# A change to a kernel

A Trainium2 kernel in raw Bass. Each change is traced through the code before it is run; then its result is given, and at the end why.

## The inputs

From the reference program:

~~~python
D_MODEL = 1024
BATCH = 1
SEQ = 256
DEPTH = 1
D_MIX = D_MODEL
D_CONV = D_MIX // 2
D_RET = D_MIX - D_CONV
N_RET_HEADS = 4
RET_HEAD_DIM = D_RET // N_RET_HEADS
CONV_WIDTH = 31
CHUNK = 128
D_FF = ((8 * D_MODEL // 3 + 255) // 256) * 256
D_PLE = 256
ROPE_BASE = 10000.0
EPS = 1e-6
D_IN = 2 * D_CONV + 4 * D_RET
DEPTH_2 = 2
GRID_W = 64
CTX_LEN = 256
N_MIXERS = 2
HEAD_DIM = 64
DA_HEADS = D_MODEL // (2 * HEAD_DIM)
NA_HEADS = D_MODEL // HEAD_DIM
NA_WIN_ROWS = 8
NA_WIN_COLS = 16
D_FF_2 = ((8 * D_MODEL + 3 * 256 - 1) // (3 * 256)) * 256
ROPE_THETA = 10000.0
Q_BLOCK = 128
_drawn_inputs = setup_inputs
def setup_inputs(seed=0):
    out = dict(first_inputs(seed))
    for name, value in second_inputs(seed + 1).items():
        if name != "x":
            out[name + "_2"] = value
    return out
def setup_inputs(seed=0):
    import zlib
    import numpy as np
    out = dict(_drawn_inputs(seed))
    spreads = {}
    factors = {'mix_pre_norm': 4.377,
     'conv_dw_b': 4.599,
     'conv_ln_w': 8.0,
     'conv_ln_b': 8.0,
     'mix_post_norm': 7.416,
     'ffn_pre_norm': 7.502,
     'ffn_post_norm': 8.0,
     'ple_post_norm': 8.0,
     'ada_b_2': 4.408,
     'norm_mix_2': 8.0,
     'norm_ffn_2': 5.067,
     'da_lambda_q1_2': 7.526,
     'da_lambda_k1_2': 8.0,
     'da_subln_2': 8.0,
     'na_rpb_2': 200.0,
     'norm_final_2': 23.274}
    for name, (base, spread) in spreads.items():
        noise = np.random.default_rng([zlib.crc32(name.encode()), seed]).standard_normal(out[name].shape)
        drawn = base * np.exp(spread * noise) if base else spread * noise
        out[name] = __import__('jax').numpy.asarray(drawn.astype(out[name].dtype))
    for name, factor in factors.items():
        out[name] = (out[name] * factor).astype(out[name].dtype)
    return out
~~~

## The kernel

This version passes the check below. Parts that the changes do not touch are left out, as marked.

~~~python
from contextlib import ExitStack
import numpy as np
import concourse.bass as bass
from concourse import mybir
F32 = mybir.dt.float32
F32R = mybir.dt.float32r
BF16 = mybir.dt.bfloat16
ALU = mybir.AluOpType
ACT = mybir.ActivationFunctionType
AX_X = mybir.AxisListType.X
P = 128
D = 1024
KT = D // P
SEQ = 256
NT = 2 * SEQ
FF = 2816
FT = FF // P
EPS = 1e-6
HALF = 4
SLOTS = 4
CONV_W = 31
CONV_T = 4
RET_H = 4
DA_H = 8
NA_H = 16
LAM_INIT = 0.2
NEG = -1.0e37
PHASES = [("in_u", 4), ("in_f", 6), ("in_v", 2), ("out", 4), ("pp", 1), ("gu", 22), ("dn", 12), ("pg", 4)]
for _l in range(2):
    PHASES += [(f"q{_l}", 4), (f"k{_l}", 4), (f"v{_l}", 4), (f"wo{_l}", 4), (f"gu{_l}", 22), (f"dn{_l}", 12)]
class Phase:
    def __init__(self, name, step0, steps, pair0):
        self.name, self.step0, self.steps, self.pair0 = name, step0, steps, pair0
        self.per_pair = 3 if name.startswith("dn") else 1
        self.body = 1 if name == "pp" else 2 * self.per_pair
        self.iters = steps // self.body
        self.pairs = 0 if name == "pp" else steps // self.per_pair
def plan():
    out, step, pair = {}, 0, 0
    for name, steps in PHASES:
        out[name] = ph = Phase(name, step, steps, pair)
        step += steps
        pair += ph.pairs
    return out, step
PH, STEPS = plan()
UNITS = 2 * STEPS
PP0 = 2 * PH["pp"].step0
PP_ROW = 2 * PH["pg"].step0 - 2
PP_BANKS = (0, 1, 0, 7)
RET_BANKS = (0, 1, 0, 1)
Q0, QP0 = 2 * PH["q0"].step0, PH["q0"].pair0
V1 = 2 * PH["v1"].step0
CHUNKS, CHUNK = 4, 6
WOVEN = CHUNK * (CHUNKS - 1)
ATT0 = 3 * DA_H
AHEAD = 4
def chunk_unit(n):
    j, m, half = n // CHUNK, n % CHUNK // 2, n % 2
    return Q0 + 8 * m + 2 * j + half
def set_of(w):
    return 1 if w >= WOVEN and w % 2 else 0
CTX_TILES = (range(0, 3), range(3, 6), range(6, KT))
XL_COUNT = {"m0": 6 * KT, "f0": 8 * KT, "m1": 10 * KT, "f1": 11 * KT}
SPREAD = ["pre1", "post1", "fpre1", "fpost1", "ple1", "m0", "f0", "m1", "f1", "final"]
SUMMED = {"post1": "out", "fpost1": "dn", "ple1": "pg", "f0": "wo0", "m1": "dn0", "f1": "wo1", "final": "dn1"}
NORMS = ["pre1", "c0", "post1", "fpre1", "fpost1", "ple1", "m0", "f0", "m1", "f1", "final"]
PCOLS = [("mix_pre", KT), ("mix_post", KT), ("ffn_pre", KT), ("ffn_post", KT), ("ple_post", KT), ("final", KT),
         ("n_mix", 2 * KT), ("n_ffn", 2 * KT), ("ada_b", 96), ("conv_w", CONV_T * CONV_W), ("conv_b", CONV_T),
         ("ln_w", CONV_T), ("ln_b", CONV_T), ("subln", 1), ("lam", 256)]
PAT = {}
_at = 0
for _n, _w in PCOLS:
    PAT[_n] = (_at, _w)
    _at += _w
NPAR = _at
ADA_UNITS = 6 * D // P
ADA_SLOTS = 4
GU_LOOP = 7
ADA_WOVEN = {"out": (1, 2, 0, 2), "gu": (1, 2, 2, 2 * GU_LOOP), "gx": (3, 4, 2 + 2 * GU_LOOP, 3 * (PH["gu"].iters - GU_LOOP))}
# ... lines 80 to 86 stand in the diff
    ADA_WOVEN[_n] = (_per, _slots, _at, _per * PH[_n].pairs)
    _at += _per * PH[_n].pairs
ADA_EARLY = ADA_WOVEN["gu0"][2]
assert _at == 2 * ADA_UNITS and ADA_EARLY == 5 * KT
def ada_row(a):
    return a + (0 if a < 2 * KT or a >= 5 * KT else KT if a < 4 * KT else -2 * KT)
def section(l, part):
    return KT * ([0, 1, 4, 2, 3, 5][part] if l == 0 else part)
def last_tenant(name, s):
    last = None
    for other, (_, slots, a0, units) in ADA_WOVEN.items():
        if other == name:
            return last
        if s < slots:
            last = max(a for a in range(a0, a0 + units) if (a - a0) % slots == s)
def slot_tenants(name, s):
    n = 0
    for other, (_, slots, _, units) in ADA_WOVEN.items():
        if other == name:
            return n
        n += units // slots if s < slots else 0
def build(nc, wall, wada, cond, xin, pin, par, tab, tab_ret, tab_rope, tab_mask, rpb, out):
    with ExitStack() as ctx:
        sems = {}
        def S(name):
            if name not in sems:
                sems[name] = ctx.enter_context(nc.semaphore(name))
            return sems[name]
        base = nc.sbuf_base
        base = (base + 31) // 32 * 32
        limit = nc.sbuf_usable_end
        arena_bytes = (limit - base) // 32 * 32
        ctx.enter_context(nc.sbuf_tensor("arena", [P, arena_bytes // 4], F32))
        cursor = [base]
        def at(name, shape, offset, dt=F32):
            size = 4 * int(np.prod(shape[1:]))
            assert offset + size <= base + arena_bytes, (name, offset + size - base - arena_bytes)
            return nc.alloc_sbuf_tensor_at(name, shape, dt, offset=offset)
        def sb(name, shape, dt=F32):
            o = cursor[0]
            cursor[0] = (o + 4 * int(np.prod(shape[1:])) + 31) // 32 * 32
            return at(name, shape, o, dt)
        class Region:
            def __init__(self, offset, size):
                self.o, self.end = offset, offset + size
            def take(self, name, shape, dt=F32):
                o = self.o
                self.o = (o + 4 * int(np.prod(shape[1:])) + 31) // 32 * 32
                assert self.o <= self.end, (name, self.o - self.end)
                return at(name, shape, o, dt)
        h = sb("h", [P, KT, NT])
        xs_at = cursor[0]
        xhl = sb("xhl", [P, 2, KT, NT], F32R)
        xh, xl = xhl[:, 0, :, :], xhl[:, 1, :, :]
        y = sb("y", [P, KT, NT])
        y_at = cursor[0] - 4 * KT * NT
        raw = sb("raw", [P, SLOTS, HALF, 256])
        wh = sb("wh", [P, SLOTS, HALF, 256], F32R)
        wl = sb("wl", [P, SLOTS, HALF, 256], F32R)
        rstd_at = cursor[0]
        rstd = sb("rstd", [P, SEQ])
        rcol = sb("rcol", [P, NT // P])
        ones = sb("ones", [P, P])
        ident = sb("ident", [P, P])
        mod = sb("mod", [P, 2, 48, 2])
        gsc = sb("gsc", [P, 2, 2, KT, 2])
        lam4 = sb("lam4", [P, 8])
        eps = sb("eps", [P, 1])
        idle = sb("idle", [P, 1])
        led = sb("led", [P, 2, 2])
        big_at = cursor[0]
        BIG = 4 * FT * NT * 2
        assert big_at + BIG <= base + arena_bytes, big_at + BIG - base - arena_bytes
        prm_at = (big_at + BIG + 31) // 32 * 32
        prm = at("prm", [P, NPAR], prm_at)
        sq = at("sq", [P, KT, NT], xs_at)
        fh = {SEQ: at("fh1", [P, FT, SEQ], big_at, F32R), NT: at("fh2", [P, FT, NT], big_at, F32R)}
# ... lines 164 to 172 stand in the diff
        r = Region(big_at, BIG)
        u = r.take("u", [P, 16, SEQ])
        vb = r.take("vb", [P, 2, 512])
        up = r.take("up", [P, CONV_T, CONV_W - 1 + SEQ])
        cy = r.take("cy", [P, CONV_T, SEQ])
        sw = r.take("sw", [P, 8, SEQ])
        st = r.take("st", [P, RET_H, 384])
        on = r.take("on", [P, 2, RET_H, P])
        dt_ = r.take("dt_", [P, RET_H, 384])
        rcs = r.take("rcs", [P, 2, SEQ])
        ssq = r.take("ssq", [P, 8])
        csb = at("csb", [P, 2, D], big_at + BIG - 8 * D)
        ada = at("ada", [P, ADA_SLOTS, D], big_at + BIG - 8 * D - 4 * D * ADA_SLOTS)
        ada_late = at("ada_late", [P, 2, D], y_at + 8 * D)
        spare = (prm_at + 4 * PAT["lam"][0] + 31) // 32 * 32
        unread = nc.alloc_sbuf_tensor_at("unread", [P, D], BF16, offset=spare)
        assert r.o <= big_at + BIG - 8 * D - 4 * D * ADA_SLOTS and spare + 2 * D <= base + arena_bytes
        mix = at("mix", [P, KT, SEQ], y_at)
        r = Region(big_at + 8 * FT * SEQ, BIG - 8 * FT * SEQ - 4 * D * (ADA_SLOTS + 2))
        ptf = r.take("ptf", [P, 2, SEQ])
        pth = r.take("pth", [P, 2, SEQ], F32R)
        ptl = r.take("ptl", [P, 2, SEQ], F32R)
        ppo = r.take("ppo", [P, KT, SEQ])
        r = Region(big_at, BIG)
        qkp = r.take("qk", [P, KT, 2, NT])
        qk = qkp[:].rearrange("p k m t -> p m k t")
        vv = r.take("vv", [P, 4, D])
        rope = r.take("rope", [P, 2, SEQ])
        qkl_at = r.o
        qkr = r.take("qkr", [P, 2, 2, NT])
        qkl = at("qkl", [P, 2, 2, NT], qkl_at, F32R)
        qkh = r.take("qkh", [P, 2, 2, NT], F32R)
        e2 = r.take("e2", [P, 2, 2, 512])
        pt = r.take("pt", [P, 2, 4, P])
        sm = r.take("sm", [P, 6, 16])
        osq = r.take("osq", [P, 2, P])
        ort = r.take("ort", [P, 4, DA_H])
        assert r.o <= big_at + BIG - 8 * D
        swh = at("sww", [P, KT, 2, SEQ], y_at)
        sww = swh[:].rearrange("p k m t -> p m k t")
        r = Region(big_at, BIG)
        q1 = r.take("q1", [P, KT, SEQ])
        k1 = r.take("k1", [P, KT, NT])
        v1 = r.take("v1", [P, 4, D])
        bias = r.take("bias", [P, 2, NA_H, SEQ])
        pt1 = r.take("pt1", [P, 2, 4, P])
        sm1 = at("sm1", [P, 4, 8], rstd_at)
        qks = r.take("qks", [P, 2, SEQ + NT], F32R)
        qksl = r.take("qksl", [P, 2, SEQ + NT], F32R)
        o1 = at("o1", [P, 2, D], y_at)
        e1 = at("e1", [P, 2, 2, 512], y_at + 8 * D)
        mask = at("mask", [P, SEQ], y_at + 12 * D)
        ps = ctx.enter_context(nc.psum_tensor("ps", [P, 8, 512], F32))
        landed = [S(f"landed{k}") for k in range(SLOTS)]
        hi_ready, lo_ready = S("hi_ready"), S("lo_ready")
        units_done = S("units_done")
        ada_landed = [S(f"ada_landed{k}") for k in range(ADA_SLOTS)]
        ada_used = S("ada_used")
        bank_free = S("bank_free")
        def sums(name):
            return rstd_ps if name == "c0" else sums_ps
        def pair_banks(j, n, wide=False):
            if n == SEQ and wide:
                return ps[:, 2 * j:2 * j + 2, 0:SEQ]
            if n == SEQ:
                return ps[:, j, :].rearrange("p (a b) -> p a b", a=2)
            return ps[:, 2 * j:2 * j + 2, :]
        def tile_bank(j, o, n, wide=False):
            return ps[:, j, o * SEQ:o * SEQ + SEQ] if n == SEQ and not wide else ps[:, 2 * j + o, 0:n]
        rope_ps = ps[:, 4, :].rearrange("p (a b) -> p a b", a=2)
        turned_ps = ps[:, 5, :].rearrange("p (a b) -> p a b", a=2)
        ret_ps = ps[:, 6:8, :]
        c0_acc = y[:, 4, SEQ:NT]
        sq_turned = at("sq_turned", [P, SEQ, KT], y_at)
        pre_acc = (y[:, 5, SEQ:NT], y[:, 6, SEQ:NT])
        def raw_tile(k):
            return ps[:, (2, 3, 5, 6)[k % HALF], 0:SEQ]
        def post_tile(k):
            return ps[:, 5 + k % 4 // 2, k % 2 * SEQ:k % 2 * SEQ + SEQ]
        def late_tile(k):
# ... lines 253 to 255 left out
        def led_before(l):
            return (KT + 1) * sum(f"gu{m}" in LED for m in range(l))
# ... lines 258 to 260 left out
        def ada_slot(name, s):
            return ada_late[:, s, :] if name in ("gu0", "dn0") else ada[:, s, :]
# ... lines 263 to 316 left out
        def _(sp):
# ... lines 318 to 334 left out
            def load_ada(name, i, s, moved=0):
# ... lines 336 to 340 left out
                if name == "gu0" and s == 0:
# ... lines 342 to 347 left out
            def stream(u0, u1, name=None):
# ... lines 349 to 357 left out
                def body(i, moved):
                    for s in range(n):
                        if name == "gu0" and isinstance(i, int):
# ... lines 361 to 364 left out
                        if name == "gu0" and isinstance(i, int):
                            turn = (((), (), (0, 1), (2, 3)), ((), (0, 1), (), (2, 3)))[i][s]
                        elif name == "gu0":
# ... lines 368 to 385 left out
                else:
                    if name == "gu0":
# ... lines 388 to 407 left out
            sp.dma_start(csb[:], bass.AP(cond.tensor, 0, [[0, P], [D, 2], [1, D]])).then_inc(S("cond_in"), 16)
# ... lines 409 to 426 left out
            for name in ("gu", "dn", "gu0", "dn0"):
                if name == "gu0":
# ... lines 429 to 558 left out
        def _(act):
# ... lines 560 to 587 left out
            def root(name, n, t0=0):
                act.wait_ge(S("sum_ready"), NORMS.index(name) + 1)
                nc.scalar.activation(rcol[:, t0 // P:n // P], sums(name)[:, t0 // P:n // P], ACT.Sqrt, scale=1.0 / D,
# ... lines 591 to 798 left out
            def gate_up(ph, n, f0):
                def first_led():
# ... lines 801 to 815 left out
                    if ph.name == "gu0":
                        condition_to(csb_late)
                def body(i, ahead=0, first=0):
                    for j in range(first, 2):
# ... lines 820 to 824 left out
                        if split:
# ... lines 826 to 828 left out
                            act.wait_ge(S(f"joined_{ph.name}"), i * 2 + (j + 1 - (ph.name in LED)))
# ... lines 830 to 836 left out
                if ph.name in LED:
                    first_led()
                    body(0, 2, 1)
                else:
                    if ph.name == "gu1":
                        second_step(ph)
                    if ph.name != "gu0":
# ... lines 844 to 872 left out
            for l in range(2):
# ... lines 874 to 985 left out
                led_ahead = f"gu{l}" in LED
# ... lines 987 to 989 left out
                if led_ahead:
                    u_ = 2 * (PH["gu1"].step0 + 2)
# ... lines 992 to 997 left out
                if l == 0 and not led_ahead:
                    for half in range(2):
# ... lines 1000 to 1002 left out
                        u_ = 2 * (PH["gu0"].step0 + 1) + half
# ... lines 1004 to 1007 left out
        def _(pe):
# ... lines 1009 to 1037 left out
            def features(ph, n, a=xh, b=xl, ktiles=KT, fresh=None, wide=False, within=None, first=0):
                led = ph.name in LED
# ... lines 1040 to 1331 left out
            for l in range(2):
# ... lines 1333 to 1503 left out
                if f"gu{l}" in LED:
# ... lines 1505 to 1513 left out
        def _(dve):
# ... lines 1515 to 1589 left out
            def condition(name, i, j, rows=None):
# ... lines 1591 to 1593 left out
                late = name in ("gu0", "dn0")
# ... lines 1595 to 1721 left out
            def gate_up(ph, n, f0):
                def first_led():
                    dve.wait_ge(S("f_lo"), f0 + 1)
                    dve.wait_ge(S("spread_kept"), 2 if n == SEQ and "gu0" in LED else 1)
                    for c in range(n // SEQ):
                        dve.wait_ge(S("led_bias"), (2 if n == SEQ and "gu0" in LED else 0) + c + 1)
# ... lines 1728 to 1741 left out
                def body(i, j0=0):
                    for j in range(j0, 2):
# ... lines 1744 to 1748 left out
                        if ph.name in JOINED:
                            dve.wait_ge(S(f"small_{ph.name}"), i * 2 + (j + 1 - (ph.name in LED)))
# ... lines 1751 to 1760 left out
                if ph.name in LED:
# ... lines 1762 to 1913 left out
            for l in range(2):
# ... lines 1915 to 2062 left out
                take_gated(PH[f"wo{l}"], n, l, 0, f"f{l}", f"gu{l}" in LED)
                recip(f"f{l}", n)
                modulate(l, 1, n, late_tile if l and "gu1" in LED else None)
# ... lines 2066 to 2079 left out
def gate_up_tiles(g, u):
    both = np.stack([g.reshape(D, FT, P), u.reshape(D, FT, P)], axis=2)
    return tiles_of(both.reshape(D, 2 * FF))
def down_tiles(w):
    padded = np.zeros((3 * 1024, D), w.dtype)
# ... lines 2085 to 2114 left out
def axial_order():
    one = np.concatenate([np.arange(0, 16), np.arange(32, 48), np.arange(16, 32), np.arange(48, 64)])
    return (np.arange(0, D, 64)[:, None] + one[None, :]).ravel()
def kernel(**inputs):
# ... lines 2119 to 2127 left out
    for l in range(2):
        qkv = g["da_wqkv_2" if l == 0 else "na_wqkv_2"][0]
        q, k, v = qkv[:, :D], qkv[:, D:2 * D], qkv[:, 2 * D:]
# ... lines 2131 to 2136 left out
    wada = g["ada_w_2"].transpose(0, 2, 1).reshape(2 * ADA_UNITS, P, D)
# ... lines 2138 to 2162 left out
    return np.ascontiguousarray(got.transpose(2, 1, 0).reshape(1, SEQ, D))
~~~

## The check

Each version is built for the chip and then run in the instruction-level simulator with its race detector on. The run must end, and the outputs must be finite and agree with the reference within bounds. A version can fail by a data race, a semaphore race, a deadlock, NaN or inf, wrong values, a read of memory that it has not written, or a refusal by the build. The simulator fills memory that was never written with NaN and refuses most reads of bytes that still belong to an earlier tile.

## Change 1, to the kernel above

~~~diff
--- before.py
+++ after.py
@@ -80,7 +80,7 @@
 OUT = (1, 3, 0, 2, 4, 5, 6, 7)
 GX_ROWS = ((0, 1), (2,))
 JOINED = ('gu1',)
-LED = ("gu1",)
+LED = ('gu0', 'gu1')
 IN_U = (0, 1, 4, 5, 2, 3, 6, 7)
 _at = sum(ADA_WOVEN["gx"][2:])
 for _n, _per, _slots in (("dn", 3, 3), ("gu0", 2, 2), ("dn0", 3, 2)):
@@ -164,9 +164,9 @@
         fl = {SEQ: at("fl1", [P, FT, SEQ], big_at + 4 * FT * SEQ, F32R),
               NT: at("fl2", [P, FT, NT], big_at + 4 * FT * NT, F32R)}
         xu = {SEQ: at("xu1", [P, 2, KT, 1, SEQ + 2], big_at + 8 * FT * SEQ, F32R),
-              NT: at("xu2", [P, 2, KT, 2, SEQ + 2], big_at + BIG - 8 * KT * (NT + 4), F32R)}
+              NT: at("xu2", [P, 2, KT, 2, SEQ + 2], big_at + BIG - 8 * D - 8 * KT * (NT + 4), F32R)}
         spread = {SEQ: at("spread1", [P, SEQ], big_at + 8 * FT * SEQ + 8 * KT * (SEQ + 2)),
-                  NT: at("spread2", [P, NT], big_at + BIG - 8 * KT * (NT + 4) - 4 * NT)}
+                  NT: at("spread2", [P, NT], big_at + BIG - 8 * D - 8 * KT * (NT + 4) - 4 * NT)}
         sf = at("sf", [P, 2, 2, NT], y_at)
         sil = at("sil", [P, 2, NT], y_at)
         ft = at("ft", [P, 2, NT], y_at + 8 * NT)
~~~

### Trace

1. The hunks in order.
 - `LED` gains `'gu0'`: the led path of `gate_up` and `features`, `led_before`, `led_ahead`, and the counts on `spread_kept` and `led_bias`.
 - `xu2` moves down by `8 * D` = 8192 bytes.
 - `spread2` moves down by the same amount.

2. Byte ranges from `big_at`.
 - `BIG` = 4·22·512·2 = 90112. `csb` is 81920..90112 and `ada` is 65536..81920.
 - `xu2` is 2·8·2·258·4 = 33024 bytes. It was 57088..90112 and is now 48896..81920.
 - `spread2` is 2048 bytes. It was 55040..57088 and is now 46848..48896.
 - The old `xu2` lay across all of `csb`; the new one ends exactly where `csb` begins. The conditioning vector therefore survives while gu0's led operand is built. No total grows.

3. Does `xu2` or `spread2` hit attention data still being read?
 - Layer 0: `qk` 0..32768, `vv` ..49152, `rope` ..51200, `qkr` ..59392, `qkh` ..67584, `e2` ..75776, `pt` ..79872, then `sm`, `osq` and `ort` to 81408.
 - The new ranges reach the tail of `vv` (46848..49152), which the old ones did not.
 - `f0` sums come after `wo0` by `SUMMED`. Each wo0 output contracts over every attention feature, so the products that read `vv` precede the gated result from which the led operand is built. Data dependence separates them, though the waits are in omitted lines.

4. Does `xu2` hit the adaLN rows in `ada`?
 - The overlap is 65536..81920, all four slots. The old position covered the same slots.
 - `ada_slot` sends `gu0` and `dn0` to `ada_late` at `y_at + 8 * D`, outside the big region. The `out`, `gu`, `gx` and `dn` tenants are consumed before layer 0's attention writes `qkh` and `e2` over those bytes. This closes.

5. Does the feed-forward output overwrite led data early?
 - `fl2` starts at 45056 with 2048 bytes per tile. Tile 0 is 45056..47104, tile 1 ..49152, tile 17 ends at 81920.
 - `xu2` covers most of tile 1's last 256 bytes through tile 17. The led step is only j = 0, since the remainder is `body(0, 2, 1)`. Tile 1 comes from pair 1, whose matmuls follow pair 0's on the tensor queue; the Trainium skill's TensorE page says matmuls complete in program order. Tile 1's write therefore follows the last `xu2` read.
 - `spread2` now touches tile 0: bytes 46848..47104 are tile 0 columns 448..511 and spread columns 0..63. The columns written are those of c = 1, while the read of those spread columns is for c = 0 in `for c in range(n // SEQ)`. The read likely comes first on VectorE, but the loop body is in omitted lines.

6. Semaphore counts.
 - gu0 has n = NT = 512, so c = 0, 1 waits `led_bias` 1 and 2. gu1 has n = SEQ and waits `2 + 0 + 1` = 3. `spread_kept` is 1 and then 2. These agree with two chunks in layer 0 and one in layer 1.
 - `led_before(1)` becomes 9 × 1 = 9, which shifts layer 1's counts.
 - `small_` and `joined_` subtract `(ph.name in LED)`, but `JOINED` is only gu1, so gu0 does not reach them through the printed gate.

7. Does the ScalarE path look after gu0's vector copy?
 - The printed `if ph.name == "gu0": condition_to(csb_late)` stands between `def first_led():` and `def body`, ahead of the `LED` branch, so this part of the function names gu0. Whether it sits in `first_led` or in another helper is not shown.
 - gu0 no longer takes the `else` branch, and the pre-split `if l == 0 and not led_ahead` is skipped with it. The led branch passes `ahead` = 2.

8. Under `if led_ahead:` stands `u_ = 2 * (PH["gu1"].step0 + 2)`. Is that reached for l = 0?
 - Yes, the assignment is. gu0 to gu1 is 22 + 12 + 16 = 50 steps, 100 units, so the slot modulo 4 is the same but any landing count would lie 25 loads ahead. A wait on that count in layer 0 would hang.
 - The use of `u_` is in omitted lines, and neighbouring code treats the layer-1 case separately, as `late_tile if l and "gu1" in LED` does. The assignment alone shows no wait.

9. Weighing. The addresses fit, `csb` is cleared, and the counts for two led phases are already written out. The riskiest new access is tile 0 of `fl2` over `spread2`, whose order is in omitted lines. The strongest remaining doubt is the gu1-named unit, which would hang. The forecast is a pass, with a hang as the main alternative.

Verdict before the run: it passes the check (chance of passing: 57 in 100).

### Result

The version passed the check. It also gave the right result on a Trainium2 chip.

## Why change 1 passed

A near version read memory that it had not written, or went out of bounds:

~~~text
RuntimeError: Attempt to read data for sbuf tensor csb_88 (id: 46) accessed memory that's potentially conflicting with
  - xu2_72 (line 124, 
~~~

From that version to this one:

~~~diff
--- before.py
+++ after.py
@@ -165,7 +165,7 @@
               NT: at("fl2", [P, FT, NT], big_at + 4 * FT * NT, F32R)}
         xu = {SEQ: at("xu1", [P, 2, KT, 1, SEQ + 2], big_at + 8 * FT * SEQ, F32R),
-              NT: at("xu2", [P, 2, KT, 2, SEQ + 2], big_at + BIG - 8 * KT * (NT + 4), F32R)}
+              NT: at("xu2", [P, 2, KT, 2, SEQ + 2], big_at + BIG - 8 * D - 8 * KT * (NT + 4), F32R)}
         spread = {SEQ: at("spread1", [P, SEQ], big_at + 8 * FT * SEQ + 8 * KT * (SEQ + 2)),
-                  NT: at("spread2", [P, NT], big_at + BIG - 8 * KT * (NT + 4) - 4 * NT)}
+                  NT: at("spread2", [P, NT], big_at + BIG - 8 * D - 8 * KT * (NT + 4) - 4 * NT)}
         sf = at("sf", [P, 2, 2, NT], y_at)
         sil = at("sil", [P, 2, NT], y_at)
~~~

The easiest break was the conditioning vector. `csb` fills 81920..90112 from `big_at`. Putting `gu0` in `LED` makes `xu2` live in layer 0. At `big_at + BIG - 8 * KT * (NT + 4)` it would span 57088..90112, all of `csb`. The new `- 8 * D` puts it at 48896..81920, ending exactly where `csb` starts; `spread2` follows at 46848..48896.

The near version differs only in those two offset lines, and its message names the pair: a read of `csb_88` against `xu2_72`. The reader is likely adaLN conditioning still due around gu0, since `condition_to(csb_late)` stands under `if ph.name == "gu0":`; the reading line is not printed. The rule comes from the message: bytes since written under another name may not be read as `csb`.

The move brings new overlaps in layer 0 with the tail of `vv`, with `rope` and the start of `qkr`, and with `fl2` tiles 0 to 4. For the attention tensors, `SUMMED` ties `f0` to `wo0`, so attention should be finished, though the waits are left out. For the `fl2` tiles the deciding loop bodies are left out; the passing run reported no conflict there. The led counts fit: `led_bias` 1 and 2 for gu0, 3 for gu1.

The trace in hindsight. The forecast was right. Step 2 decided it: the old `xu2` covered `csb`, the new one stops at 81920. One slip, in step 5: "covers most of tile 1's last 256 bytes" is wrong, for `xu2` starts at 48896 and tile 1 ends at 49152, so it covers all 256. The conclusion there does not change. The other ranges and counts recount correctly, but step 3 names only `vv` where `rope` and the start of `qkr` (to 55040) are newly reached too, and step 5 does not say that `spread2` columns 64..511 lie in tile 1. The result settles step 8's doubt: the gu1-named `u_` caused no hang. Steps 3, 4, 5, 7 and 8 leaned on left-out lines, and the order of the tile 0 access that step 9 names is in lines of `first_led` that are not printed.

To carry over. When a change switches on a buffer placed at a fixed offset for a phase that did not use it, compute its byte range and look for a neighbour, such as `csb` here, that is still to be read in that phase.
